# A change to a kernel

A Trainium2 kernel in Tile. Each change is traced through the code before it is run; then its result is given, and at the end why.

## The inputs

From the reference program:

~~~python
D_MODEL = 2048
BATCH = 1
SEQ = 512
DEPTH = 1
RG_WIDTH = D_MODEL // 2
RG_BLOCKS = 16
RG_BLOCK_DIM = RG_WIDTH // RG_BLOCKS
RG_CONV = 4
RG_C = 8.0
ATTN_HEADS = 8
ATTN_HEAD_DIM = 64
ATTN_V_DIM = 2 * ATTN_HEAD_DIM
ATTN_QK_WIDTH = ATTN_HEADS * 2 * ATTN_HEAD_DIM
ATTN_WIDTH = ATTN_HEADS * ATTN_V_DIM
MIX_WIDTH = RG_WIDTH + ATTN_WIDTH
IN_WIDTH = 2 * RG_WIDTH + 2 * ATTN_QK_WIDTH + ATTN_WIDTH
IN_SPLITS = (RG_WIDTH, 2 * RG_WIDTH, 2 * RG_WIDTH + ATTN_QK_WIDTH, 2 * RG_WIDTH + 2 * ATTN_QK_WIDTH)
D_FF = 5632
FFN_CONV = 3
Q_BLOCK = 128
DEEPNORM_ALPHA = (2.0 * DEPTH) ** 0.25
DEEPNORM_BETA = (8.0 * DEPTH) ** -0.25
LN_EPS = 1e-5
RMS_EPS = 1e-5
kernel_name = "hymba_rglru_diffattn_alibi_convffn_deepnorm"
_drawn_inputs = setup_inputs
def setup_inputs(seed: int = 0) -> dict:
    key = jax.random.key(seed)
    ks = jax.random.split(key, 24)
    f32 = jnp.float32
    nrm = lambda k, shape, s: jax.random.normal(k, shape, f32) * s
    a0 = jax.random.uniform(ks[9], (DEPTH, RG_WIDTH), f32, minval=0.9, maxval=0.999)
    return {
        "x": jax.random.normal(ks[0], (BATCH, SEQ, D_MODEL), f32),
        "w_in": nrm(ks[1], (DEPTH, D_MODEL, IN_WIDTH), D_MODEL ** -0.5),
        "rg_conv_w": nrm(ks[2], (DEPTH, RG_CONV, RG_WIDTH), RG_CONV ** -0.5),
        "rg_conv_b": nrm(ks[3], (DEPTH, RG_WIDTH), 0.01),
        "rg_gate_a_w": nrm(ks[4], (DEPTH, RG_BLOCKS, RG_BLOCK_DIM, RG_BLOCK_DIM), RG_BLOCK_DIM ** -0.5),
        "rg_gate_a_b": nrm(ks[5], (DEPTH, RG_WIDTH), 0.01),
        "rg_gate_x_w": nrm(ks[6], (DEPTH, RG_BLOCKS, RG_BLOCK_DIM, RG_BLOCK_DIM), RG_BLOCK_DIM ** -0.5),
        "rg_gate_x_b": nrm(ks[7], (DEPTH, RG_WIDTH), 0.01),
        "rg_lambda": jnp.log(a0) - jnp.log1p(-a0),
        "lam_q1": nrm(ks[10], (DEPTH, ATTN_HEAD_DIM), 0.1),
        "lam_k1": nrm(ks[11], (DEPTH, ATTN_HEAD_DIM), 0.1),
        "lam_q2": nrm(ks[12], (DEPTH, ATTN_HEAD_DIM), 0.1),
        "lam_k2": nrm(ks[13], (DEPTH, ATTN_HEAD_DIM), 0.1),
        "subln_g": 1.0 + nrm(ks[14], (DEPTH, ATTN_V_DIM), 0.02),
        "w_out": nrm(ks[15], (DEPTH, MIX_WIDTH, D_MODEL), MIX_WIDTH ** -0.5 * DEEPNORM_BETA),
        "ln_mix_g": 1.0 + nrm(ks[16], (DEPTH, D_MODEL), 0.02),
        "ln_mix_b": nrm(ks[17], (DEPTH, D_MODEL), 0.02),
        "w_up": nrm(ks[18], (DEPTH, D_MODEL, 2 * D_FF), D_MODEL ** -0.5),
        "ffn_conv_w": nrm(ks[19], (DEPTH, FFN_CONV, 2 * D_FF), FFN_CONV ** -0.5),
        "ffn_conv_b": nrm(ks[20], (DEPTH, 2 * D_FF), 0.01),
        "w_down": nrm(ks[21], (DEPTH, D_FF, D_MODEL), D_FF ** -0.5 * DEEPNORM_BETA),
        "ln_ffn_g": 1.0 + nrm(ks[22], (DEPTH, D_MODEL), 0.02),
        "ln_ffn_b": nrm(ks[23], (DEPTH, D_MODEL), 0.02),
    }
def setup_inputs(seed=0):
    import zlib
    import numpy as np
    out = dict(_drawn_inputs(seed))
    spreads = {}
    factors = {'rg_conv_b': 23.838,
     'rg_gate_a_b': 200.0,
     'rg_gate_x_b': 187.259,
     'lam_q1': 8.0,
     'subln_g': 8.0,
     'ln_mix_g': 2.768,
     'ln_mix_b': 2.697,
     'ffn_conv_b': 8.0,
     'ln_ffn_g': 22.619,
     'ln_ffn_b': 23.016,
     'rg_gate_a_w': 3.454}
    for name, (base, spread) in spreads.items():
        noise = np.random.default_rng([zlib.crc32(name.encode()), seed]).standard_normal(out[name].shape)
        drawn = base * np.exp(spread * noise) if base else spread * noise
        out[name] = __import__('jax').numpy.asarray(drawn.astype(out[name].dtype))
    for name, factor in factors.items():
        out[name] = (out[name] * factor).astype(out[name].dtype)
    return out
~~~

## The kernel

This version passes the check below.

~~~python
import math
from contextlib import ExitStack
import concourse.bass as bass
import concourse.tile as tile
from concourse import mybir
from concourse._compat import with_exitstack
from concourse.bass_utils import run_bass_kernel_spmd as _run
from concourse.masks import make_identity
F32 = mybir.dt.float32
F32R = mybir.dt.float32r
AF = mybir.ActivationFunctionType
ALU = mybir.AluOpType
PSUM = bass.MemoryType.PSUM
P = 128
S = 512
D = 2048
KT = D // P
RG = 1024
RGT = RG // P
H = 8
DH = 64
QB = S // P
DFF = 5632
FT = DFF // P
CHUNKS = [20, 20, 4]
ALPHA = 2.0 ** 0.25
LN_EPS = 1e-5
RMS_EPS = 1e-5
LAM_INIT = 0.8 - 0.6 * math.exp(-0.3 * 0)
NEG = -3.4028234663852886e38
C_CONVW = 0
C_CONVB = C_CONVW + RGT * 4
C_BA = C_CONVB + RGT
C_BX = C_BA + RGT
C_LAM = C_BX + RGT
C_SUB = C_LAM + RGT
C_G1 = C_SUB + 1
C_B1 = C_G1 + KT
C_G2 = C_B1 + KT
C_B2 = C_G2 + KT
C_FW = C_B2 + KT
C_FB = C_FW + 2 * FT * 3
C_LQ = C_FB + 2 * FT
NC_ = C_LQ + 4 * DH
A_BUFS = 62
T_BUFS = 12
RAW_BUFS = 3
RAW_UP = 6
W_BUFS = 3
TK = 0.65
LAG = 5.0
WARM = 7
HALF = S // 2
AHEAD = 5
PLAN = [
    ("v", 0), ("qk", 0), ("x", 0), ("x", 1), ("rec", 0), ("qk", 1), ("g", 0), ("g", 1),
    ("qk", 2), ("x", 2), ("x", 3), ("rec", 1), ("qk", 3), ("g", 2), ("g", 3),
    ("v", 1), ("qk", 4), ("x", 4), ("x", 5), ("rec", 2), ("qk", 5), ("x", 6), ("x", 7),
    ("rec", 3), ("qk", 6), ("qk", 7), ("g", 4), ("g", 5), ("g", 6), ("g", 7),
]
PLAIN = 4
PRODUCTS = ["p1", "p5", "p6", "p2", "p7", "p3", "p4"]
POOL_DT = [2, 5, 8, 11, 14]
DVE_DT = [3, 7, 11, 15]
ORDER = [8, 9, 10, 11, 12, 13, 0, 1, 2, 3, 4, 5, 14, 15, 6, 7]
def f32(ap):
    return ap.bitcast(F32)
@with_exitstack
def trunk_kernel(ctx, tc, xT, w_qkg, w_v, gate_w, w_out0, w_out, w_up0, w_up, w_down, consts, out):
    nc = tc.nc
    const = ctx.enter_context(tc.tile_pool(name="const", bufs=1))
    wp = ctx.enter_context(tc.tile_pool(name="wp", bufs=1))
    act = ctx.enter_context(tc.tile_pool(name="act", bufs=1))
    tmp = ctx.enter_context(tc.tile_pool(name="tmp", bufs=1))
    early = ctx.enter_context(ExitStack())
    rawp = early.enter_context(tc.tile_pool(name="rawp", bufs=1))
    att = early.enter_context(tc.tile_pool(name="att", bufs=1))
    dram = ctx.enter_context(tc.tile_pool(name="dram", bufs=1, space=bass.MemoryType.DRAM))
    psum = ctx.enter_context(tc.tile_pool(name="psum", bufs=1, space=PSUM))
    def bank():
        return psum.tile([P, S], F32, tag="ps", bufs=8, name="ps")
    def a_tile(dt=F32R, name="a"):
        return act.tile([P, S], dt, tag="a", bufs=A_BUFS, name=name)
    def t_tile(dt=F32, name="t"):
        return tmp.tile([P, S], dt, tag="t", bufs=T_BUFS, name=name)
    def small(n, name="sm"):
        return tmp.tile([P, n], F32, tag="sm", bufs=16, name=name, padded_shape=[P, 8])
    def split(src, hi=None, lo=None, mk=a_tile):
        hi = mk(F32R, "hi") if hi is None else hi
        lo = mk(F32R, "lo") if lo is None else lo
        nc.scalar.activation(hi, src, AF.Copy)
        nc.vector.tensor_tensor(lo, src, f32(hi), ALU.subtract)
        return hi, lo
    def mm3(ps, w, x, first, last, onto=False):
        for n, (a, b) in enumerate(((w[0], x[0]), (w[0], x[1]), (w[1], x[0]))):
            nc.tensor.matmul(
                ps, a, b, start=first and n == 0, stop=last and n == 2, skip_group_check=onto
            )
    clock = [0.0]
    side = []
    def spawn(gen, delay):
        side.append([clock[0] + delay, gen])
    def tick(us):
        clock[0] += us
        for task in list(side):
            while task[0] <= clock[0]:
                try:
                    task[0] = clock[0] + next(task[1])
                except StopIteration:
                    side.remove(task)
                    break
    class Weights:
        def __init__(self):
            self.srcs, self.raws, self.parts = [], [], []
            self.pool, self.bufs, self.hold = rawp, RAW_BUFS, False
        def push(self, srcs, keep=False):
            self.srcs.extend((src, keep) for src in srcs)
        def push_tile(self, w, keep=False):
            self.push([w[:, n * 1024 : (n + 1) * 1024] for n in range(2)], keep)
        def raw(self):
            return self.pool.tile([P, 1024], F32, tag="raw", bufs=self.bufs, name="raw")
        def pair(self):
            return [
                wp.tile([P, 1024], F32R, tag=f"w{z}", bufs=W_BUFS, name=f"w{z}") for z in ("hi", "lo")
            ]
        def load(self, upto=RAW_BUFS):
            while self.srcs and len(self.raws) < upto and not self.hold:
                raw = self.raw()
                src, keep = self.srcs.pop(0)
                n = src.shape[-1]
                nc.sync.dma_start(raw[:, :n], src)
                self.raws.append((raw, n, keep))
        def split(self):
            raw, n, keep = self.raws.pop(0)
            halves = []
            if not keep:
                pair = self.pair()
            for i in range(n // 512):
                c = slice(i * 512, (i + 1) * 512)
                to = [None, None] if keep else [z[:, c] for z in pair]
                halves.append(split(raw[:, c], *to))
            self.parts.append(halves)
        def take(self):
            self.load()
            while self.raws and len(self.parts) < 2:
                self.split()
                self.load()
            return self.parts.pop(0)
    W = Weights()
    cst = const.tile([P, NC_], F32, name="cst")
    def col(i, n=1):
        return cst[:, i : i + n]
    ident = const.tile([P, P], F32, name="ident")
    ones = const.tile([P, P], F32, name="ones")
    ones_r = const.tile([P, P], F32R, name="ones_r")
    eps_ln = const.tile([P, 1], F32, name="eps_ln")
    eps_rms = const.tile([P, 1], F32, name="eps_rms")
    ndist = const.tile([P, S + P], F32, name="ndist")
    nlam = const.tile([P, 1], F32, name="nlam")
    subg = const.tile([P, 1], F32, name="subg")
    c8 = const.tile([P, RGT], F32, name="c8")
    nc8 = const.tile([P, RGT], F32, name="nc8")
    def constants():
        make_identity(nc, ident)
        nc.vector.memset(ones, 1.0)
        nc.vector.tensor_copy(ones_r, ones)
        nc.vector.memset(eps_ln, LN_EPS)
        nc.vector.memset(eps_rms, RMS_EPS)
        ndi = t_tile(mybir.dt.int32, "ndi")
        nc.gpsimd.iota(ndi, pattern=[[1, S]], base=-(S - P), channel_multiplier=-1)
        nc.gpsimd.tensor_copy(ndist[:, :S], ndi)
        nc.gpsimd.memset(ndist[:, S:], NEG)
        nc.gpsimd.affine_select(
            out=ndist[:, S - P : S],
            in_=ndist[:, S - P : S],
            compare_op=ALU.is_ge,
            fill=NEG,
            base=0,
            pattern=[[-1, P]],
            channel_multiplier=1,
        )
        lam_p = small(2, "lam_p")
        lprod = t_tile(F32, "lprod")
        for i in range(2):
            o = C_LQ + 2 * i * DH
            nc.vector.tensor_tensor(
                lprod[:, i * DH : (i + 1) * DH], col(o, DH), col(o + DH, DH), ALU.mult
            )
            nc.vector.reduce_sum(
                lam_p[:, i : i + 1], lprod[:, i * DH : (i + 1) * DH], axis=mybir.AxisListType.X
            )
        lam_e = small(2, "lam_e")
        nc.scalar.activation(lam_e, lam_p, AF.Exp)
        nc.vector.tensor_tensor(nlam, lam_e[:, 1:2], lam_e[:, 0:1], ALU.subtract)
        nc.vector.tensor_scalar_add(nlam, nlam, -LAM_INIT)
        nc.vector.tensor_scalar_mul(subg, col(C_SUB), 1.0 - LAM_INIT)
        lam = col(C_LAM, RGT)
        labs = small(RGT, "labs")
        nc.scalar.activation(labs, lam, AF.Abs)
        u = small(RGT, "u")
        nc.scalar.activation(u, labs, AF.Exp, scale=-1.0)
        den = small(RGT, "den")
        nc.vector.tensor_scalar_add(den, u, 2.0)
        nc.vector.reciprocal(den, den)
        s_ = small(RGT, "s")
        nc.vector.tensor_tensor(s_, u, den, ALU.mult)
        s2 = small(RGT, "s2")
        nc.vector.tensor_tensor(s2, s_, s_, ALU.mult)
        poly = small(RGT, "poly")
        nc.vector.memset(poly, 1.0 / 19.0)
        for k in range(17, 0, -2):
            nc.vector.tensor_tensor(poly, poly, s2, ALU.mult)
            nc.vector.tensor_scalar_add(poly, poly, 1.0 / k)
        nc.vector.tensor_tensor(poly, poly, s_, ALU.mult)
        lmin = small(RGT, "lmin")
        nc.vector.tensor_scalar(lmin, lam, 0.0, 8.0, ALU.min, ALU.mult)
        nc.vector.scalar_tensor_tensor(c8, poly, -16.0, lmin, ALU.mult, ALU.add)
        nc.vector.tensor_scalar_mul(nc8, c8, -1.0)
    mix = [None] * KT
    x = [None] * KT
    warm = t_tile(F32R, "warm")
    nc.vector.memset(f32(warm), 0.0)
    wps = bank()
    for _ in range(WARM):
        nc.tensor.matmul(wps, warm[:, :P], warm, start=True, stop=True)
    vt = [None] * QB
    def load_x(kt):
        if kt < KT:
            x[kt] = t_tile(F32, "xraw")
            nc.sync.dma_start(x[kt], xT[kt])
    def v_proj(n):
        pv = [bank() for _ in range(QB)]
        if n == 0:
            load_x(0)
            W.load(1)
            load_x(1)
            W.load(2)
            load_x(2)
            load_x(3)
            W.load(3)
        for unit in range(KT // 2):
            if n == 0:
                x[2 * unit] = split(x[2 * unit])
            parts = W.take()
            if n + unit == 0:
                parts += W.take()
            if n == 0:
                x[2 * unit + 1] = split(x[2 * unit + 1])
                load_x(2 * unit + 4)
                load_x(2 * unit + 5)
            for i in range(2):
                kt = 2 * unit + i
                for tt in range(QB):
                    xs = [z[:, tt * P : (tt + 1) * P] for z in x[kt]]
                    mm3(pv[tt], xs, parts[i], kt == 0, kt == KT - 1)
                tick(4 * TK)
            if n == 0 and unit == 0:
                nc.sync.dma_start(cst, consts)
            if n == 0 and unit == 4:
                constants()
        for tt in range(QB):
            vt[tt] = split(pv[tt])
    def proj():
        ps = bank()
        for half in range(2):
            parts = W.take()
            for kk in range(8):
                kt = half * 8 + kk
                hi, lo = parts[kk // 4]
                c = slice((kk % 4) * P, (kk % 4 + 1) * P)
                mm3(ps, (hi[:, c], lo[:, c]), x[kt], kt == 0, kt == KT - 1)
                if kt < KT - 1:
                    tick(TK)
        return ps
    def attention(h, q, k, v):
        bias = att.tile([P, S + P], F32, tag="bias", bufs=1, name="bias")
        nc.gpsimd.tensor_scalar(
            bias, ndist, float(2.0 ** (-8.0 * (h + 1) / H)), 0.0, ALU.mult, ALU.add
        )
        def scores(qb):
            L = max((qb + 1) * P, 256)
            off = (QB - 1 - qb) * P
            mx = small(2, "mx")
            sc = []
            for c in range(2):
                ps = bank()
                qs = q[c][:, qb * P : (qb + 1) * P]
                nc.tensor.matmul(ps[:, :L], qs, k[c][:, :L], start=True, stop=False)
                nc.tensor.matmul(ps[:, :L], qs, k[2 + c][:, :L], start=False, stop=True)
                s = t_tile(F32, "s")
                nc.vector.tensor_tensor_reduce(
                    s[:, :L], ps[:, :L], bias[:, off : off + L], scale=1.0, scalar=NEG,
                    op0=ALU.add, op1=ALU.max, accum_out=mx[:, c : c + 1],
                )
                sc.append(s)
            nmx = small(2, "nmx")
            nc.vector.tensor_scalar_mul(nmx, mx, -1.0)
            den = small(2, "den")
            for c in range(2):
                nc.scalar.activation(
                    sc[c][:, :L], sc[c][:, :L], AF.Exp, bias=nmx[:, c : c + 1],
                    accum_out=den[:, c : c + 1],
                )
            rec = small(2, "rec")
            nc.vector.reciprocal(rec, den)
            nc.vector.tensor_tensor(rec[:, 1:2], rec[:, 1:2], nlam, ALU.mult)
            L = (qb + 1) * P
            nc.vector.tensor_scalar_mul(sc[0][:, :L], sc[0][:, :L], rec[:, 0:1])
            nc.vector.scalar_tensor_tensor(
                sc[0][:, :L], sc[1][:, :L], rec[:, 1:2], sc[0][:, :L], ALU.mult, ALU.add
            )
            return sc[0]
        def turn(qb, w, wt):
            pt = bank()
            for kb in range(qb + 1):
                nc.tensor.transpose(
                    pt[:, kb * P : (kb + 1) * P], w[:, kb * P : (kb + 1) * P], ident
                )
            src = pt[:, : (qb + 1) * P].rearrange("p (b q) -> p b q", q=P)
            dst = slice((qb % 2) * P, (qb % 2 + 1) * P)
            hi, lo = (z[:, : qb + 1, dst] for z in wt)
            nc.scalar.activation(hi, src, AF.Copy)
            nc.vector.tensor_tensor(lo, src, f32(hi), ALU.subtract)
        def pair(pr):
            n = 2 * (pr + 1)
            return [
                att.tile([P, n, 2 * P], F32R, tag=f"wt{pr}", bufs=2, name="wt") for _ in range(2)
            ]
        def values(po, pr, wt):
            n = 2 * (pr + 1)
            for kb in range(n):
                vs = [z[:, (h % 4) * P : (h % 4 + 1) * P] for z in v[kb]]
                mm3(
                    po[:, pr * 2 * P : (pr + 1) * 2 * P], vs, [z[:, kb, :] for z in wt],
                    kb == 0, kb == n - 1,
                )
        po = None
        prev = scores(0)
        yield LAG
        for pr in range(2):
            wt = pair(pr)
            for z in wt:
                nc.gpsimd.memset(f32(z[:, 2 * pr + 1, :P]), 0.0)
            cur = scores(2 * pr + 1)
            turn(2 * pr, prev, wt)
            yield LAG
            if pr == 0:
                prev = scores(2)
            turn(2 * pr + 1, cur, wt)
            yield LAG
            if pr == 0:
                po = bank()
            values(po, pr, wt)
        sq = t_tile(F32, "sq")
        nc.scalar.activation(sq, po, AF.Square)
        sqs = split(sq, mk=t_tile)
        yield 4.0
        pss = bank()
        for i in range(2):
            nc.tensor.matmul(pss, ones_r, sqs[i], start=i == 0, stop=i == 1)
        rs = t_tile(F32, "rs")
        nc.scalar.activation(rs, pss, AF.Sqrt, scale=1.0 / P, bias=eps_rms)
        nc.vector.reciprocal(rs, rs)
        o = a_tile(F32, "mix")
        nc.vector.scalar_tensor_tensor(o, po, subg, rs, ALU.mult, ALU.mult)
        mix[RGT + h] = o
    def rg_in(j):
        ps = proj()
        uu = t_tile(F32, "uu")
        nc.scalar.activation(
            uu, ps, AF.Identity, scale=col(C_CONVW + 4 * j + 3), bias=col(C_CONVB + j)
        )
        for t in range(1, 4):
            nc.vector.scalar_tensor_tensor(
                uu[:, t:], ps[:, : S - t], col(C_CONVW + 4 * j + 3 - t), uu[:, t:],
                ALU.mult, ALU.add,
            )
        return uu, split(uu, mk=t_tile)
    def recurrence(j0, us, w):
        hi, lo = w
        gates = []
        for i, (uu, s) in enumerate(us):
            for g in range(2):
                c = slice((2 * i + g) * P, (2 * i + g + 1) * P)
                pg = bank()
                mm3(pg, (hi[:, c], lo[:, c]), s, True, True)
                gt = t_tile(F32, "gt")
                nc.scalar.activation(gt, pg, AF.Sigmoid, bias=col((C_BA, C_BX)[g] + j0 + i))
                gates.append(gt)
        ms, as_ = [], []
        for i in range(2):
            j, r = j0 + i, gates[2 * i]
            a = t_tile(F32, "a")
            nc.scalar.activation(a, r, AF.Exp, scale=c8[:, j : j + 1])
            nc.scalar.activation(r, r, AF.Tanh, scale=nc8[:, j : j + 1])
            as_.append(a)
        for i in range(2):
            uu, ig, r, a = us[i][0], gates[2 * i + 1], gates[2 * i], as_[i]
            nc.gpsimd.tensor_tensor(ig, ig, uu, ALU.mult)
            m = t_tile(F32, "m")
            nc.vector.tensor_tensor(m, a, a, ALU.mult)
            nc.vector.scalar_tensor_tensor(m, m, 1.0, r, ALU.add, ALU.mult)
            ms.append(m)
        for m in ms:
            nc.scalar.activation(m, m, AF.Sqrt)
        for i in range(2):
            nc.vector.tensor_tensor(ms[i], ms[i], gates[2 * i + 1], ALU.mult)
            hh = a_tile(F32, "hh")
            nc.vector.tensor_tensor_scan(hh, as_[i], ms[i], 0.0, ALU.mult, ALU.add)
            mix[j0 + i] = hh
        yield 0.0
    def rg_gate(j):
        ps = proj()
        g = t_tile(F32, "gg")
        nc.scalar.activation(g, ps, AF.Gelu_apprx_tanh)
        nc.vector.tensor_tensor(mix[j], mix[j], g, ALU.mult)
    def qk_of(h):
        comp = [slice(0, DH), slice(DH, P)]
        ps = proj()
        q = [a_tile(F32R, "q") for _ in range(2)]
        for c in range(2):
            own, other = comp[c], comp[1 - c]
            nc.scalar.activation(q[c][own], ps[own], AF.Copy, scale=DH**-0.5)
            nc.vector.scalar_tensor_tensor(
                q[c][other], ps[own], DH**-0.5, f32(q[c][own]), ALU.mult, ALU.subtract
            )
        ps = proj()
        k = [a_tile(F32R, "k") for _ in range(4)]
        for c in range(2):
            nc.gpsimd.memset(f32(k[2 + c][comp[1 - c]]), 0.0)
        for c in range(2):
            own, other = comp[c], comp[1 - c]
            split(ps[own], k[c][own], k[2 + c][own])
            nc.scalar.activation(k[c][other], ps[own], AF.Copy)
        spawn(attention(h, q, k, list(vt)), 6.5)
    for kind, i in PLAN:
        if kind == "v":
            if i == 0:
                W.push([w_v[0, 0, :, :512], w_v[0, 0, :, 512:]])
            W.push([w_v[i, u] for u in range(1 - i, KT // 2)])
        elif kind == "rec":
            W.push([gate_w[i]], keep=True)
        else:
            t = {"qk": 2 * i, "x": 2 * H + i, "g": 2 * H + RGT + i}[kind]
            for n in range(2 if kind == "qk" else 1):
                W.push_tile(w_qkg[t + n])
    W.push([w_out0[u] for u in range(KT // 4)])
    for dt in range(KT - 2):
        W.push_tile(w_out[dt], keep=dt == KT - 4)
    W.push([w_up0[u] for u in range(KT // 2)], keep=True)
    for i in range(2, PLAIN):
        for g in range(2):
            W.push_tile(w_up[2 * (i - 2) + g])
    ms = [None] * KT
    def split_mix():
        for i, f in enumerate(ORDER):
            while mix[f] is None:
                yield TK
            ms[i] = split(mix[f])
            yield 2 * TK
    us = {}
    for kind, i in PLAN:
        if kind == "v":
            v_proj(i)
        elif kind == "qk":
            qk_of(i)
        elif kind == "x":
            us[i] = rg_in(i)
        elif kind == "rec":
            spawn(recurrence(2 * i, [us.pop(2 * i), us.pop(2 * i + 1)], W.take()[0]), 4.0)
        else:
            if i == RGT - 2:
                spawn(split_mix(), 0.0)
            rg_gate(i)
        tick(TK)
    class Norm:
        def __init__(self):
            self.zs, self.qs = t_tile(F32, "zs"), t_tile(F32, "qs")
            self.m, self.r = t_tile(F32, "mean"), t_tile(F32, "rstd")
            self.ps = {}
        def shift(self, y):
            pc = bank()
            nc.tensor.matmul(pc, ones, y, start=True, stop=True)
            self.c = t_tile(F32, "shift")
            nc.scalar.activation(self.c, pc, AF.Copy, scale=1.0 / P)
        def add(self, j, y, tok=slice(0, S), eng=nc.gpsimd):
            zs, qs = self.zs[:, tok], self.qs[:, tok]
            if j == 0:
                nc.scalar.activation(qs, y, AF.Square)
                eng.tensor_copy(zs, y)
            else:
                sq = t_tile(F32, "sq")[:, tok]
                nc.scalar.activation(sq, y, AF.Square)
                (nc.vector if j == KT - 2 else eng).tensor_tensor(zs, zs, y, ALU.add)
                eng = nc.vector if j == KT - 2 else nc.gpsimd
                eng.tensor_tensor(qs, qs, sq, ALU.add)
        def sums(self, z, q, tok, first):
            if first:
                self.ps[tok.start] = bank()
            for i, t in enumerate((z, q)):
                nc.tensor.matmul(
                    self.ps[tok.start][:, i * HALF : (i + 1) * HALF], ones, t,
                    start=first and i == 0, stop=not first and i == 1,
                )
        def presum(self, tok):
            self.sums(self.zs[:, tok], self.qs[:, tok], tok, True)
        def last(self, y, tok):
            sq = t_tile(F32, "sq")[:, tok]
            nc.scalar.activation(sq, y, AF.Square)
            self.sums(y, sq, tok, False)
            ps = self.ps.pop(tok.start)
            m, r = self.m[:, tok], self.r[:, tok]
            nc.scalar.activation(r, ps[:, :HALF], AF.Square, scale=1.0 / D)
            nc.vector.tensor_scalar_mul(m, ps[:, :HALF], 1.0 / D)
            nc.vector.scalar_tensor_tensor(r, ps[:, HALF:], 1.0 / D, r, ALU.mult, ALU.subtract)
            nc.scalar.activation(r, r, AF.Sqrt, bias=eps_ln)
            nc.vector.reciprocal(r, r)
        def apply(self, y, tok, sub=nc.vector, mul=nc.vector):
            sub.tensor_tensor(y, y, self.m[:, tok], ALU.subtract)
            mul.tensor_tensor(y, y, self.r[:, tok], ALU.mult)
    halves = [slice(0, HALF), slice(HALF, S)]
    norm = Norm()
    ys, xrs, wl = [], [], []
    def residual(dt, ps):
        y = a_tile(F32, "y")
        nc.vector.scalar_tensor_tensor(y, xrs.pop(0), ALPHA, ps, ALU.mult, ALU.add)
        if dt == 0:
            norm.shift(y)
        nc.vector.tensor_tensor(y, y, norm.c, ALU.subtract)
        ys.append(y)
        norm.add(dt, y)
    for dt in range(KT):
        if dt == 3:
            W.hold = True
        if W.hold and not W.raws:
            assert not side
            early.close()
            W.pool = ctx.enter_context(tc.tile_pool(name="rawu", bufs=1))
            W.bufs, W.hold = RAW_UP, False
            W.load()
        xr = t_tile(F32, "xr")
        nc.sync.dma_start(xr, xT[dt])
        xrs.append(xr)
        if dt == 0:
            continue
        if dt == 1:
            pair = [bank(), bank()]
            for u in range(KT // 4):
                parts = W.take()
                for kk in range(4):
                    i = 4 * u + kk
                    tick(2 * TK)
                    assert ms[i] is not None
                    hi, lo = parts[kk // 2]
                    for o in range(2):
                        c = slice((kk % 2 * 2 + o) * P, (kk % 2 * 2 + o + 1) * P)
                        mm3(pair[o], (hi[:, c], lo[:, c]), ms[i], i == 0, i == KT - 1)
            for o in range(2):
                residual(o, pair[o])
            continue
        if dt >= KT - 2:
            wl.append([W.take(), W.take()])
            ys.append(a_tile(F32, "y"))
            continue
        ps = bank()
        for n in range(2):
            parts = W.take()
            for kk in range(8):
                i = n * 8 + kk
                hi, lo = parts[kk // 4]
                c = slice((kk % 4) * P, (kk % 4 + 1) * P)
                mm3(ps, (hi[:, c], lo[:, c]), ms[i], i == 0, i == KT - 1)
        residual(dt, ps)
    for tok in halves:
        for dt in range(KT - 2, KT):
            ps = bank()
            for i in range(KT):
                hi, lo = wl[dt - KT + 2][i // 8][i % 8 // 4]
                c = slice((i % 4) * P, (i % 4 + 1) * P)
                mm3(ps[:, tok], (hi[:, c], lo[:, c]), [z[:, tok] for z in ms[i]], i == 0, i == KT - 1)
                if dt == KT - 1 and i == 11:
                    norm.presum(tok)
            y = ys[dt][:, tok]
            nc.vector.scalar_tensor_tensor(
                y, xrs[dt - KT + 2][:, tok], ALPHA, ps[:, tok], ALU.mult, ALU.add
            )
            nc.vector.tensor_tensor(y, y, norm.c[:, tok], ALU.subtract)
            if dt < KT - 1:
                norm.add(dt, y, tok)
            else:
                norm.last(y, tok)
    x1 = [[None, None] for _ in range(KT)]
    x1d = dram.tile([KT, P, S], F32, name="x1d")
    hidd = dram.tile([FT, P, S], F32, name="hidd")
    ks = [k for j in range(KT // 2) for k in (j, j + KT // 2)]
    pu = [bank() for _ in range(4)]
    wu = [None] * KT
    def sides(z):
        return z[:, :HALF], z[:, HALF:]
    def up_first(n, tok):
        kt, h = ks[n], int(tok.start > 0)
        if wu[n] is None:
            wu[n : n + 2] = W.take()
        x1[kt][h] = a_tile(F32R, "x1")
        y = ys[kt][:, tok]
        norm.apply(y, tok, nc.gpsimd if h and n > 1 else nc.vector)
        nc.scalar.activation(y, y, AF.Identity, scale=col(C_G1 + kt), bias=col(C_B1 + kt))
        xs = split(y, *sides(x1[kt][h]))
        hi, lo = wu[n]
        for t in range(4):
            c = slice(t * P, (t + 1) * P)
            mm3(pu[t][:, tok], (hi[:, c], lo[:, c]), xs, n + h == 0, n == KT - 1 and h == 1)
        if h and n % 2:
            for k in (ks[n - 1], kt):
                nc.sync.dma_start(x1d[k], ys[k])
    for n in range(KT + AHEAD):
        if n < KT:
            up_first(n, halves[0])
        if n >= AHEAD:
            up_first(n - AHEAD, halves[1])
    form = {}
    def forms(j):
        a, b = ys[j], ys[j + KT // 2]
        sub = nc.gpsimd.tensor_tensor
        t14, t23 = t_tile(F32, "t14"), t_tile(F32, "t23")
        (t1, t4), (t2, t3) = sides(t14), sides(t23)
        (b11, b12), (b21, b22) = sides(a), sides(b)
        sub(t1, b12, b11, ALU.subtract)
        sub(t2, t1, b22, ALU.subtract)
        sub(t4, t2, b21, ALU.add)
        sub(t3, b22, b12, ALU.subtract)
        h14, l14 = a_tile(F32R, "hi"), a_tile(F32R, "lo")
        nc.scalar.activation(h14, t14, AF.Copy, scale=-1.0)
        nc.vector.scalar_tensor_tensor(l14, t14, -1.0, f32(h14), ALU.mult, ALU.subtract)
        h23, l23 = split(t23)
        form["p1", j], form["p2", j] = sides(x1[j][0]), sides(x1[j + KT // 2][0])
        form["p3", j] = sides(x1[j + KT // 2][1])
        form["p5", j], form["p4", j] = zip(sides(h14), sides(l14))
        form["p6", j], form["p7", j] = zip(sides(h23), sides(l23))
    def conv(t, src, ti, *ds):
        for d in ds:
            nc.vector.scalar_tensor_tensor(
                t[:, d:], src[:, : S - d], col(C_FW + 3 * ti + 2 - d), t[:, d:], ALU.mult, ALU.add
            )
    def tap(src, ti):
        t = t_tile(F32, "cv")
        nc.scalar.activation(t, src, AF.Identity, scale=col(C_FW + 3 * ti + 2), bias=col(C_FB + ti))
        return t
    def activate(i, pss):
        g, u = [tap(ps, 2 * i + n) for n, ps in enumerate(pss)]
        conv(g, pss[0], 2 * i, 1, 2)
        conv(u, pss[1], 2 * i + 1, 1, 2)
        nc.scalar.activation(g, g, AF.Gelu_apprx_tanh)
        nc.vector.tensor_tensor(g, g, u, ALU.mult)
        nc.sync.dma_start(hidd[i], g)
    class Pair:
        def __init__(self, i):
            self.i, self.raw, self.w = i, {}, {}
        def load(self, *names):
            for name in names:
                g, n = {"r21": (1, 0), "r22": (1, 1), "r11": (0, 0), "r12": (0, 1)}[name]
                raw = self.raw[name] = W.raw()
                nc.sync.dma_start(raw, w_up[2 * (self.i - 2) + g][:, n * 1024 : (n + 1) * 1024])
        def onto(self, name, src):
            g, n = src
            nc.gpsimd.dma_start(
                self.raw[name], w_up[2 * (self.i - 2) + g][:, n * 1024 : (n + 1) * 1024],
                accum_op=ALU.add,
            )
        def split(self, name, raw):
            self.w[name] = split(self.raw[raw], *W.pair())
        def before(self, at):
            add = nc.vector.tensor_tensor
            if at == -6:
                self.load("r21")
                self.onto("r21", (1, 1))
            elif at == -4:
                self.load("r11", "r12")
            elif at == -2:
                self.split("p1", "r11")
                s2 = self.raw["s2"] = W.raw()
                add(s2, self.raw["r21"], self.raw["r11"], ALU.add)
                self.onto("r11", (1, 0))
            elif at == -1:
                self.split("p5", "r21")
            elif at == 0:
                self.load("r22")
                self.split("p6", "s2")
            elif at == 1:
                self.split("p2", "r12")
            elif at == 2:
                add(self.raw["s2"], self.raw["s2"], self.raw["r12"], ALU.add)
                self.split("p7", "r11")
            elif at == 3:
                self.split("p3", "s2")
            elif at == 4:
                self.split("p4", "r22")
        def product(self, at):
            if at == 0:
                self.x, self.y, self.z = [bank()[:, :HALF] for _ in range(3)]
            name = PRODUCTS[at]
            ps = {"p5": self.y, "p3": self.y, "p2": self.z}.get(name, self.x)
            new = name in ("p1", "p5", "p2")
            hi, lo = self.w.pop(name)
            n = KT // 2
            for j in range(n):
                c = slice(j * P, (j + 1) * P)
                mm3(ps, (hi[:, c], lo[:, c]), form[name, j], new and j == 0, j == n - 1, not new)
        def early(self, at):
            copy, add = nc.scalar.activation, nc.vector.tensor_tensor
            a, b = slice(0, HALF), slice(HALF, S)
            if at == 1:
                self.cg = a_tile(F32, "cg")
                copy(self.cg[:, a], self.x, AF.Copy)
            elif at == 2:
                self.p5 = t_tile(F32, "p5")[:, :HALF]
                copy(self.p5, self.y, AF.Copy)
            elif at == 3:
                copy(self.cg[:, b], self.x, AF.Copy)
            elif at == 4:
                add(self.cg[:, a], self.cg[:, a], self.z, ALU.add)
            elif at == 5:
                self.cu = a_tile(F32, "cu")
                copy(self.cu[:, b], self.x, AF.Copy, scale=-1.0)
            elif at == 6:
                add(self.cg[:, b], self.cg[:, b], self.y, ALU.add)
                add(self.cu[:, b], self.cu[:, b], self.p5, ALU.subtract)
            elif at == 7:
                copy(self.cu[:, a], self.x, AF.Copy, scale=-1.0)
        def late(self, at):
            if at == 6:
                self.g = tap(self.cg, 2 * self.i)
                conv(self.g, self.cg, 2 * self.i, 1)
            elif at == 7:
                conv(self.g, self.cg, 2 * self.i, 2)
                self.u = tap(self.cu, 2 * self.i + 1)
            elif at == 8:
                conv(self.u, self.cu, 2 * self.i + 1, 1)
            elif at == 9:
                nc.scalar.activation(self.g, self.g, AF.Gelu_apprx_tanh)
            elif at == 10:
                conv(self.u, self.cu, 2 * self.i + 1, 2)
            elif at == 11:
                nc.vector.tensor_tensor(self.g, self.g, self.u, ALU.mult)
            elif at == 12:
                nc.sync.dma_start(hidd[self.i], self.g)
    pairs = [Pair(i) for i in range(PLAIN, FT)]
    NP = len(PRODUCTS)
    def step(k, what, *reach):
        for n, pair in enumerate(pairs):
            if k - NP * n in range(*reach):
                getattr(pair, what)(k - NP * n)
    activate(0, pu[:2])
    activate(1, pu[2:])
    j = 0
    for i in range(2, PLAIN):
        pss = []
        for g in range(2):
            ps = bank()
            for half in range(2):
                parts = W.take()
                left = 4 * (PLAIN - i) - 2 * g - half
                if left <= 6:
                    step(-left, "before", -6, 5)
                for kk in range(8):
                    kt = half * 8 + kk
                    hi, lo = parts[kk // 4]
                    c = slice((kk % 4) * P, (kk % 4 + 1) * P)
                    for h, tok in enumerate(halves):
                        mm3(
                            ps[:, tok], (hi[:, c], lo[:, c]), sides(x1[kt][h]),
                            kt + h == 0, kt == KT - 1 and h == 1,
                        )
                forms(j)
                j += 1
            pss.append(ps)
        activate(i, pss)
    W.push([w_down[n] for n in range(sum(CHUNKS[:-1]) * 2)])
    W.push([w_down[n] for n in range(sum(CHUNKS[:-1]) * 2, FT * 2)], keep=True)
    hid = {}
    def ready(upto):
        for i in range(len(hid), min(upto, FT)):
            t = t_tile(F32, "hid")
            nc.sync.dma_start(t, hidd[i])
            hid[i] = split(t)
    last = NP * len(pairs)
    for k in range(last):
        step(k, "early", 1, 8)
        step(k, "before", -6, 5)
        step(k, "late", 6, 13)
        step(k, "product", 0, NP)
        ready({last - 5: 4, last - 3: 12, last - 2: 16}.get(k, 0))
        if k == last - 4:
            W.load()
    for k in range(last, last + 6):
        step(k, "early", 1, 8)
        step(k, "late", 6, 13)
    def down_blocks():
        while True:
            for hi, lo in W.take():
                for n in range(4):
                    c = slice(n * P, (n + 1) * P)
                    yield hi[:, c], lo[:, c]
    acc, wd = [], down_blocks()
    norm2 = Norm()
    at = 0
    for c, n in enumerate(CHUNKS[:-1]):
        ready(at + n)
        for dt in range(KT):
            if c == 0:
                acc.append(a_tile(F32, "acc"))
                nc.sync.dma_start(acc[dt], x1d[dt])
            ps = bank()
            for kk in range(n):
                mm3(ps, next(wd), hid[at + kk], kk == 0, kk == n - 1)
                if dt == KT - 1 and kk:
                    ready(at + n + kk)
            nc.vector.scalar_tensor_tensor(
                acc[dt], acc[dt], 1.0 if c else ALPHA, ps, ALU.mult, ALU.add
            )
            if c == len(CHUNKS) - 2:
                if dt == 3:
                    norm2.shift(acc[0])
                for d in range(4) if dt == 3 else [dt] if dt > 3 else []:
                    nc.gpsimd.tensor_tensor(acc[d], acc[d], norm2.c, ALU.subtract)
        at += n
    CH = CHUNKS[-1]
    ready(FT)
    hs = [hid[FT - CH + k] for k in range(CH)]
    def finish(tok, dp):
        o = t_tile(F32, "o")
        for i in range(2):
            dt = 2 * dp + i
            y = acc[dt][:, tok]
            norm2.apply(y, tok, *[nc.gpsimd if dt in POOL_DT else nc.vector] * 2)
            oi, g, b = o[:, i * HALF : (i + 1) * HALF], col(C_G2 + dt), col(C_B2 + dt)
            if dt in DVE_DT:
                nc.vector.tensor_scalar(oi, y, g, b, ALU.mult, ALU.add)
            else:
                nc.scalar.activation(oi, y, AF.Identity, scale=g, bias=b)
        nc.sync.dma_start(out[:, 2 * dp : 2 * dp + 2, tok], o.rearrange("p (i t) -> p i t", i=2))
    wd = []
    for tok in halves:
        for dt in range(KT):
            if len(wd) <= dt:
                wd.extend(W.take())
            hi, lo = wd[dt]
            ps = bank()[:, tok]
            for kk in range(CH):
                cc = slice(kk * P, (kk + 1) * P)
                mm3(ps, (hi[:, cc], lo[:, cc]), [z[:, tok] for z in hs[kk]], kk == 0, kk == CH - 1)
            if dt == KT - 1:
                norm2.presum(tok)
            y = acc[dt][:, tok]
            nc.vector.tensor_tensor(y, y, ps, ALU.add)
            if dt < KT - 1:
                norm2.add(dt, y, tok, nc.vector)
            else:
                norm2.last(y, tok)
            if tok.start and dt % 2:
                finish(halves[0], dt // 2)
    for dp in range(KT // 2):
        finish(halves[1], dp)
_INS = ["xT", "w_qkg", "w_v", "gate_w", "w_out0", "w_out", "w_up0", "w_up", "w_down", "consts"]
def _layout(inputs):
    import numpy as np
    g = {k: np.asarray(v) for k, v in inputs.items()}
    f = np.float32
    def tiles(w, cols):
        k = w.shape[0] // P
        w = w.reshape(k, P, -1, P)
        return np.ascontiguousarray(w.transpose(2, 1, 0, 3)[cols]).reshape(len(cols), P, k * P)
    a = {}
    a["xT"] = np.ascontiguousarray(g["x"][0].T).reshape(KT, P, S)
    w = g["w_in"][0]
    rgx, rgg = list(range(0, 8)), list(range(8, 16))
    qk = [t for h in range(H) for t in (16 + h, 24 + h)]
    a["w_qkg"] = tiles(w, qk + rgx + rgg)
    wv = w[:, 4096:].reshape(KT // 2, 2, P, 2, 512)
    a["w_v"] = np.ascontiguousarray(wv.transpose(3, 0, 2, 1, 4)).reshape(2, KT // 2, P, 1024)
    gw = np.zeros((RGT // 2, P, 2, 2, P), f)
    for i, n in enumerate(("rg_gate_a_w", "rg_gate_x_w")):
        b = g[n][0].reshape(RGT // 2, 2, 2, 64, 64)
        gw[:, :64, :, i, :64] = b[:, :, 0].transpose(0, 2, 1, 3)
        gw[:, 64:, :, i, 64:] = b[:, :, 1].transpose(0, 2, 1, 3)
    a["gate_w"] = gw.reshape(RGT // 2, P, 4 * P)
    wo = g["w_out"][0].reshape(KT, P, D)[ORDER].reshape(D, D)
    a["w_out"] = tiles(wo, list(range(2, KT)))
    w = wo.reshape(KT // 4, 4, P, KT, P)[:, :, :, :2]
    a["w_out0"] = np.ascontiguousarray(w.transpose(0, 2, 1, 3, 4)).reshape(KT // 4, P, 1024)
    up = [t for i in range(FT) for t in (i, FT + i)]
    a["w_up"] = tiles(g["w_up"][0], up[4:])
    w = g["w_up"][0].reshape(2, KT // 2, P, 2 * FT, P)[:, :, :, up[:4]]
    a["w_up0"] = np.ascontiguousarray(w.transpose(1, 2, 0, 3, 4)).reshape(KT // 2, P, 1024)
    wd = g["w_down"][0].reshape(FT, P, KT, P)
    parts, at = [], 0
    for n in CHUNKS:
        w = wd[at : at + n].transpose(1, 2, 0, 3).reshape(P, -1, 1024)
        parts.append(w.transpose(1, 0, 2))
        at += n
    a["w_down"] = np.ascontiguousarray(np.concatenate(parts))
    c = np.zeros((P, NC_), f)
    def put(at, v):
        c[:, at : at + v.shape[1]] = v
    put(C_CONVW, g["rg_conv_w"][0].reshape(4, RGT, P).transpose(2, 1, 0).reshape(P, -1))
    for at, n in ((C_CONVB, "rg_conv_b"), (C_BA, "rg_gate_a_b"), (C_BX, "rg_gate_x_b"),
                  (C_LAM, "rg_lambda"), (C_SUB, "subln_g"), (C_G1, "ln_mix_g"),
                  (C_B1, "ln_mix_b"), (C_G2, "ln_ffn_g"), (C_B2, "ln_ffn_b")):
        put(at, g[n][0].reshape(-1, P).T)
    fw = g["ffn_conv_w"][0].reshape(3, 2 * FT, P)[:, up]
    put(C_FW, fw.transpose(2, 1, 0).reshape(P, -1))
    put(C_FB, g["ffn_conv_b"][0].reshape(2 * FT, P)[up].T)
    for i, n in enumerate(("lam_q1", "lam_k1", "lam_q2", "lam_k2")):
        put(C_LQ + i * DH, np.broadcast_to(g[n][0], (P, DH)))
    a["consts"] = c
    return a
def build(arrays):
    import concourse.bacc as bacc
    nc = bacc.Bacc("TRN2", target_bir_lowering=False, num_devices=1)
    args = [
        nc.dram_tensor(f"in_{n}", arrays[n].shape, F32, kind="ExternalInput").ap() for n in _INS
    ]
    args.append(nc.dram_tensor("out", (P, KT, S), F32, kind="ExternalOutput").ap())
    with tile.TileContext(nc) as tc:
        trunk_kernel(tc, *args)
    return nc
def kernel(**inputs):
    import numpy as np
    arrays = _layout(inputs)
    nc = build(arrays)
    r = _run(nc, [{f"in_{n}": arrays[n] for n in _INS}], core_ids=[0])
    got = r.results[0]["out"]
    return np.ascontiguousarray(got.transpose(1, 0, 2).reshape(D, S).T)[None]
~~~

## The check

Each version is built for the chip and then run in the instruction-level simulator with its race detector on. The run must end, and the outputs must be finite and agree with the reference within bounds. A version can fail by a data race, a semaphore race, a deadlock, NaN or inf, wrong values, a read of memory that it has not written, or a refusal by the build. The simulator fills memory that was never written with NaN and refuses most reads of bytes that still belong to an earlier tile. Tile gives a tile its slot at its first write; tiles of one tag take their slots in the order in which the code first writes them, while other ready work may be reordered; a deadlock over slots is found when the kernel is built.

## Change 1, to the kernel above

~~~diff
--- before.py
+++ after.py
@@ -42,7 +42,7 @@
 C_FB = C_FW + 2 * FT * 3
 C_LQ = C_FB + 2 * FT
 NC_ = C_LQ + 4 * DH
-A_BUFS = 62
+A_BUFS = 59
 T_BUFS = 12
 RAW_BUFS = 3
 RAW_UP = 6
~~~

### Trace

1. The diff has one hunk. `A_BUFS = 62` becomes `A_BUFS = 59`. It is read only in `a_tile`, which makes `[P, S]` tiles of tag "a" in pool `act`, 512 x 4 = 2048 bytes per partition each. The tag shrinks by 6 KiB. No bank, index, shape or other tag changes.

2. Space: the only change is a smaller reservation, so the build gains room. This closes at once.

3. Who holds tag "a" during `PLAN`? `x[2 * unit] = split(x[2 * unit])` and its odd twin make hi and lo for 16 tiles, which is 32. Each `proj` reads `x[kt]` for all 16, and the last is `("g", 7)`, so all 32 live to the end of `PLAN`. `vt[tt] = split(pv[tt])` makes 8. The second set, from `("v", 1)`, serves heads 4 to 7.

4. Do both v sets overlap? Head 3 is spawned before g2, g3 and v1. These tick 20.8 and about 41.6 us, while an attention needs about 37. Head 3's `values` therefore precede the second set in code order, so v counts 8 once.

5. Other holders, until `split_mix` starts, are one `hh` per RG tile, one `o` per head, `q` (2) plus `k` (4) per head, and 2 per gate weight (`keep=True`, 512 columns). `hh` and `o` sit in `mix`. `rg_gate` rewrites `mix[j]` in place, and their last reader is `split_mix`, spawned only at `if i == RGT - 2`, that is, at `("g", 6)`.

6. First trip, head 0: x 32 + v 8 + q/k 6 = 46, which fits in 59. Middle, head 4, at the end of `qk_of(4)`: x 32, v 8, hh 0 to 3 (`("rec", 1)` has run, rec 2 has not), o for heads 0 to 3, q/k 6, giving 54. This also fits.

7. Head 6. From the spawn of attention 5, the ticks are 0.65, x6 10.4, x7 10.4, rec3 0.65, then two projections of 15 x 0.65 = 9.75. `q` is created at 31.85 and `k` at 41.6. Attention 5 starts at 6.5 and, rounded to ticks, resumes near 11.7, 16.9, 22.1 (`scores(3)`, which frees q/k of head 5), 27.3, 32.5 and 37.05, where `o` is made. So o of head 5 comes before k of head 6 in code order. Recurrence 3, spawned with delay 4.0, also makes hh 6 and 7 during the first projection of head 6, and its gate tiles have their last read there.

8. The sum at `k = [a_tile(F32R, "k") for _ in range(4)]` of head 6 is x 32 + v 8 + hh 8 + o 6 + q 2 = 56, plus k 4 = 60. With 62 this fits; with 59 the last tile has no slot. The first writes run k[2], k[3] (the memsets), k[0], k[1], so k[1] is the one left waiting.

9. Can a slot free itself without k[1]? The q/k tiles of head 6 are released only by its `scores`. `scores(0)` with c = 1 multiplies `k[c]`, which is k[1]. v is read by `values` of heads 6 and 7, so it stays. hh and o leave only through `split_mix`, whose `ms` tiles have the same tag and are first written later.

10. Could the remaining projections run early and release x? They are q7, k7 and g4 to g7. Their results sit in tag "ps". Attention 6 starts 6.5 us after its spawn, inside the q7 projection, so its `scores(0)` banks come before the bank of k7 in code order. The c = 1 bank is first written by `nc.tensor.matmul(ps[:, :L], qs, k[c][:, :L], start=True, stop=False)`, which needs k[1]. Tiles of one tag are first written in code order, so the k7 and g4 to g7 banks wait behind it, and x is never released. The loop closes: k[1] waits for a slot, and every slot waits for work behind k[1].

11. Does the same count explain why 62 is enough? 60 for k6, then q7 makes 62. k7's four tiles lie before attention 6's `scores(3)` in code order (22.1 against 20.15 us), but that read does not depend on k7. It can run first and free six slots. So the passing value agrees with the count, and 59 is one below the 60 that cannot be reduced.

12. Later phases need not be reached. No value is altered by the change, and no race or stale read is suggested by it.

13. Forecast: the certain fault is the slot cycle at head 6's k[1], independent of schedule. It is found as a deadlock when the kernel is built, before any instruction is simulated.

Verdict before the run: it deadlocks (chance of passing: 4 in 100).

### Result

The version deadlocked.

~~~text
DeadlockException: Deadlock detected!
Tile wt_4207 (needed by I-4209, InstMemset from kernel.py::343) is waiting for a slot of tag 'wt0' of pool 'att' (bufs=2); all of that tag's slots are held by wt_3942, wt_3943.
Tile bias_4141 (needed by I-4142, InstTensorScalarPtr from kernel.py::277) is waiting for a slot of tag 'bias' (without tag= or offset=, a tile's tag is its name) of pool 'att' (bufs=1); all of that tag's slots are held by bias_3877.
Tile wt_4367 (needed by I-4369, InstMemset from kernel.py::343) is waiting for a slot of tag 'wt1' of pool 'att' (bufs=2); all of that tag's slots are held by wt_4081, wt_4082.
Tile k_3819 (needed by I-3827, InstActivation from kernel.py::91) is waiting for a slot of tag 'a' of pool 'act' (bufs=59); all of that tag's slots are held by hh_1038, hh_1041, hh_1968, hh_1971, hh_3174, hh_3177, hh_3671, hh_3674, hi_117, hi_141, hi_174, hi_186, hi_218, hi_230, hi_262, hi_2672, hi_2676, hi_2680, hi_2684, hi_274, hi_306, hi_318, hi_412, hi_424, hi_456, hi_468, hi_496, hi_508, k_3818, k_3820, k_3821, lo_118, lo_142, lo_175, lo_187, lo_219, lo_231, lo_263, lo_2673, lo_2677, lo_2681, lo_2685, lo_275, lo_307, lo_319, lo_413, lo_425, lo_457, lo_469, lo_497, lo_509, mix_1151, mix_15 [cut]
Tile whi_4057 (needed by I-4059, InstActivation from kernel.py::91) is waiting for a slot of tag 'whi' (without tag= or offset=, a tile's tag is its name) of pool 'wp' (bufs=3); all of that tag's slots are held by whi_3863, whi_3925, whi_3986.
Tile raw_4063 (needed by I-4064, InstDMACopy from kernel.py::131) is waiting for a slot of tag 'raw' (without tag= or offset=, a tile's tag is its name) of pool 'rawp' (bufs=3); all of that tag's slots are held by raw_3869, raw_3931, raw_3992.
If the tiles on a line above must be live at the same time, raise bufs= for their tag or give some of them another tag.
  line 930, in kernel: nc = build(arrays)
  line 924, in build: with tile.TileContext(nc) as tc:
~~~

## Trying a fix

Steps 8 to 10 found this: `k_3819`, waiting in the `split` copy for tag 'a' (bufs=59), is head 6's k[1], the 60th tile; `k_3818`, `k_3820` and `k_3821` already hold slots. The holder list is cut. A repair must supply this one slot; 60 keeps two of the three removed.

~~~diff
--- before.py
+++ after.py
@@ -43,5 +43,5 @@
 C_LQ = C_FB + 2 * FT
 NC_ = C_LQ + 4 * DH
-A_BUFS = 59
+A_BUFS = 60
 T_BUFS = 12
 RAW_BUFS = 3
~~~

k[1] of head 6 gets the sixtieth slot, so its `scores(0)` runs. With 60, q7 and k7 wait for attention 6's `scores(3)`, and head 6's o waits for attention 7's; none of those reads needs the waiting tiles. Later peaks also reach 60: ms 32, ys 16, kept w_out 8, first w_up0 part 4; and the sixth `forms`. Space stays below the original by 4 KiB. The zero slack is the risk. Chance of passing: 87 in 100.

The patched version passed the check.

The run confirms that one more slot removes the deadlock and that the later peaks fit in 60 tiles; the patched version was not run on a chip. The patch cures the fault for the check and adds no order to the code. It gives up one of the three slots the change removed, keeping two, a saving of 4 KiB per partition. No other printed place needs mending.

## Why change 1 failed

The check's rule decides the case: a tile gets its slot at its first write, and tiles of one tag are first written in code order. Here the `scores(0)` matmul that reads the waiting `k[1]` is also the first write of a bank of tag "ps", so it holds back every later bank of that tag. Before the change, `A_BUFS = 62` protected these lines, with two slots to spare at head 6's last `k` tile.

On a chip. The build stops while the instructions are being ordered, so no program exists and nothing reaches a chip.

The trace in hindsight. The forecast was right. Steps 8 to 10 decided it and hold: the sum of 60 at head 6, `k[1]` as the tile left waiting, and the loop through `scores(0)`.

The times in step 7 add up: the `k` tiles come at 0.65 + 10.4 + 10.4 + 0.65 + 9.75 + 9.75 = 41.6 us, after head 5's `o` at 37.05.

The two runs bear out step 11's claim that 60 is the floor: 59 deadlocks and the patched version passes with 60, so head 7's `q` and `k` can wait for head 6's `scores(3)`. Step 10's bank ordering rests on the same-tag rule; the message has no line for tag "ps". The phases that step 12 left open fit in 60, as the patched version's pass shows.

To carry over. When a tag's `bufs` is cut, add up the tiles of that tag live at each allocation in code order, and ask whether any holder's last reader can run without the tile that is still waiting. Only holders whose release does not depend on that tile may be subtracted from the sum.
